# A change to a kernel

A Trainium2 kernel in raw Bass. Each change is traced through the code before it is run; then its result is given, and at the end why.

## The inputs

From the reference program:

~~~python
D_MODEL = 1024
BATCH = 1
SEQ = 1024
DEPTH = 1
HG_HEADS = 4
HG_DK = 128
HG_DV = 128
HG_WIDTH = HG_HEADS * HG_DK
HG_CHUNK = 64
DA_HEADS = 4
DA_HEAD = 64
DA_VDIM = 2 * DA_HEAD
DA_QK_WIDTH = DA_HEADS * 2 * DA_HEAD
DA_WIDTH = DA_HEADS * DA_VDIM
Q_BLOCK = 128
ROPE_THETA = 10000.0
N_GROUPS = 4
EXPERTS_PER_GROUP = 8
N_EXPERTS = N_GROUPS * EXPERTS_PER_GROUP
TOP_K = 2
D_FF_EXPERT = 512
MOE_BLOCK = 128
EPS = 1e-6
IN_COLS = 4 * HG_WIDTH + 2 * DA_QK_WIDTH + DA_WIDTH + 2 * D_MODEL
HEAD_DIM = 64
MIX_WIDTH = D_MODEL
A_HEADS = (MIX_WIDTH // 2) // HEAD_DIM
A_KV_HEADS = 2
A_GROUP = A_HEADS // A_KV_HEADS
B_HEADS = (MIX_WIDTH // 2) // HEAD_DIM
WINDOW = 128
BLOCK = 128
D_FF = 4 * D_MODEL
A_Q_W = A_HEADS * HEAD_DIM
A_KV_W = A_KV_HEADS * HEAD_DIM
B_W = B_HEADS * HEAD_DIM
IN_SPLITS = tuple(np.cumsum([A_Q_W, A_KV_W, A_KV_W, B_W, B_W, B_W]).tolist())
IN_WIDTH = A_Q_W + 2 * A_KV_W + 3 * B_W + B_HEADS
_drawn_inputs = setup_inputs
def setup_inputs(seed=0):
    out = dict(first_inputs(seed))
    for name, value in second_inputs(seed + 1).items():
        if name != "x":
            out[name + "_2"] = value
    return out
def setup_inputs(seed=0):
    import zlib
    import numpy as np
    out = dict(_drawn_inputs(seed))
    spreads = {}
    factors = {'hg_out_norm': 3.116,
     'b_router_group': 3.491,
     'attn_norm_g_2': 5.658,
     'q_norm_a_2': 8.0,
     'k_norm_a_2': 8.0,
     'sink_logits_2': 193.978,
     'q_norm_b_2': 8.0,
     'k_norm_b_2': 8.0,
     'mlp_norm_g_2': 3.506}
    for name, (base, spread) in spreads.items():
        noise = np.random.default_rng([zlib.crc32(name.encode()), seed]).standard_normal(out[name].shape)
        drawn = base * np.exp(spread * noise) if base else spread * noise
        out[name] = __import__('jax').numpy.asarray(drawn.astype(out[name].dtype))
    for name, factor in factors.items():
        out[name] = (out[name] * factor).astype(out[name].dtype)
    return out
~~~

## The kernel

This version passes the check below. Parts that the changes do not touch are left out, as marked.

~~~python
from contextlib import ExitStack
import math
import numpy as np
import concourse.bass as bass
import concourse.mybir as mybir
from concourse.alu_op_type import AluOpType as ALU
ACT = mybir.ActivationFunctionType
AX = mybir.AxisListType
F32, F32R, BF16, I32 = mybir.dt.float32, mybir.dt.float32r, mybir.dt.bfloat16, mybir.dt.int32
P = 128
S, D = 1024, 1024
NT, ND = S // P, D // P
N = 512
# ... lines 14 to 26 left out
HD, AH, AKV, BH = 64, 8, 2, 8
# ... lines 28 to 30 left out
RING = 4
def chain(eng, sem):
    n = [0]
    def done(ins):
        n[0] += 1
        ins.then_inc(sem, 1)
        return n[0]
    def then(ins):
        eng.wait_ge(sem, done(ins))
# ... lines 40 to 53 left out
class Env:
    def __init__(self, nc, ctx, dram):
        self.nc, self.ctx, self.d, self.nsem = nc, ctx, dram, 0
        base = (nc.sbuf_base + 31) // 32 * 32
        ctx.enter_context(nc.sbuf_tensor("arena", [P, 207 * KB // 4], F32))
        self.mem = Mem(nc, base)
        self.pair = [ctx.enter_context(nc.psum_tensor(f"banks{i}", [P, 2 * N], F32)) for i in range(4)]
        self.bank = [self.pair[i // 2][:, i % 2 * N:i % 2 * N + N] for i in range(8)]
# ... lines 62 to 73 left out
    def sem(self, name):
        self.nsem += 1
        self.sems.append(self.nc.alloc_semaphore(name=f"{name}_{self.nsem}"))
        return self.sems[-1]
# ... lines 78 to 86 left out
        self.sync, self.scalar, self.vector, self.tensor, self.ready = sync, scalar, vector, tensor, ready
class FirstColumns:
    BETWEEN = 3
    def __init__(self, v, w, cols, gain, raw_kb, hi_kb, lo_kb, gain_kb, small_kb, ready, free, link_name):
        at, sem = v.mem.at, v.sem
        self.v, self.w, self.gain, self.cols, self.ready, self.free = v, w, gain, cols, ready, free
# ... lines 93 to 101 left out
        self.link = sem(link_name)
# ... lines 103 to 159 left out
    def multiply(self, pe, t):
        rows_ = slice(t * P, (t + 1) * P)
        hi, lo, out = self.v.act_hi, self.v.act_lo, self.v.bank[t % 2][:, :]
        pe.wait_ge(self.act_lo_done, 2 * t + 2)
        if t >= 2:
            pe.wait_ge(self.free, t - 1)
        for k in range(ND):
            if t == 0:
                pe.wait_ge(self.lo_done, k + 1)
            pe.matmul(out, hi[:, k, rows_], self.hi[:, k, :], start=(k == 0), stop=False)
            pe.matmul(out, hi[:, k, rows_], self.lo[:, k, :], start=False, stop=False)
            mm = pe.matmul(out, lo[:, k, rows_], self.hi[:, k, :], start=False, stop=(k == ND - 1))
            if k == (self.BETWEEN if t else self.BETWEEN_FIRST) and t + 1 < NT:
                self.turn(pe, t + 1)
        mm.then_inc(self.ready, 1)
# ... lines 175 to 233 left out
class FirstOfBlock2(FirstColumns):
    SPARE = (38, 10)
    XS, SLOTS, BETWEEN_FIRST = 3, 3, FirstColumns.BETWEEN
    def __init__(self, v):
# ... lines 238 to 242 left out
        self.added, self.second_in = v.sem("added"), v.sem("second_row_in")
# ... lines 244 to 247 left out
    def sync(self, sp):
# ... lines 249 to 251 left out
        for t in range(1, NT):
            if t >= self.SLOTS:
                sp.wait_ge(self.added, t - self.SLOTS + 1)
            sp.dma_start(self.y[t % self.SLOTS][:, :, :], rows_of[t, :, 0:TOPK, :]).then_inc(self.rows_in[t], 16)
    def square(self, act, t):
        act.wait_ge(self.added, t + 1)
# ... lines 258 to 276 left out
    def vector(self, dve):
        _, then = chain(dve, self.link)
        def add(t):
            x = self.v.xres[:, t, :]
            for k in range(TOPK):
                dve.wait_ge(self.second_in if t == 0 and k else self.rows_in[t], 16)
                ins = dve.scalar_tensor_tensor(out=x, in0=self.y_row(t, k), scalar=self.v.e_w[:, k, t:t + 1], in1=x, op0=ALU.mult, op1=ALU.add)
                if k == 0:
                    then(ins)
            ins.then_inc(self.added, 1)
# ... lines 287 to 296 left out
    def __init__(self, kind, parts, cols, act, k, first, last, b0=0):
        self.kind, self.parts, self.cols, self.act, self.k = kind, parts, cols, act, k
        self.first, self.last, self.b0 = first, last, b0
        self.after = None
        self.units = NT if kind == "nat" else 2 * (cols // P)
class Ring:
    def __init__(self, v):
        self.v = v
        self.landed = [v.sem(f"w_landed{i}") for i in range(RING)]
# ... lines 306 to 321 left out
class LastColumns:
    XS = 4
    def __init__(self, v, w, gain, act, raw_kb, hi_kb, lo_kb, gain_kb, junk_kb, xs_kb, start, free, freed):
        at, sem = v.mem.at, v.sem
# ... lines 326 to 334 left out
        self.out_done, self.added, self.squared = sem("last_out"), sem("last_added"), sem("last_squared")
# ... lines 336 to 351 left out
    def multiply(self, pe, t):
        hi, lo = self.act
        rows_ = slice(t * P, (t + 1) * P)
        out = self.v.bank[t % 2][:, :]
        if t < 2:
            pe.wait_ge(self.free, self.freed + t + 1)
        else:
            pe.wait_ge(self.added, t - 1)
        for k in range(ND):
            if t == 0:
                pe.wait_ge(self.lo_done, k + 1)
            pe.matmul(out, hi[:, k, rows_], self.hi[:, k, :], start=(k == 0), stop=False)
            pe.matmul(out, hi[:, k, rows_], self.lo[:, k, :], start=False, stop=False)
            mm = pe.matmul(out, lo[:, k, rows_], self.hi[:, k, :], start=False, stop=(k == ND - 1))
        mm.then_inc(self.out_done, 1)
    def add(self, dve, t):
        dve.wait_ge(self.out_done, t + 1)
        x = self.v.xres[:, t, N:]
        dve.tensor_tensor(x, self.v.bank[t % 2], x, ALU.add).then_inc(self.added, 1)
    def square(self, act, t):
        act.wait_ge(self.added, t + 1)
# ... lines 373 to 403 left out
def dense_stage(v, tiles, dve_program, act_steps=None, act_after=None, sp_before=None, sp_steps=None, sems=None, prelude=None, tail=None, ring=None, head=None):
    nc, sem = v.nc, v.sem
    started = RING if ring else 0
    ring = ring or Ring(v)
    landed, hi_done, lo_done, used = ring.landed, ring.hi_done, ring.lo_done, sem("w_used")
    ready, free = sems
    act_steps, sp_steps = act_steps or {}, sp_steps or {}
    turns = [(tile, range(tile.units), n) for n, tile in enumerate(tiles)]
    with nc.Block() as block:
        @block.sync
        def _(sp):
            def load(sp, i):
                if i >= RING:
                    sp.wait_ge(lo_done, i - RING + 1)
                for ap, c0, c1 in turns[i][0].parts:
                    sp.dma_start(v.w_raw[:, i % RING, c0:c1], ap).then_inc(landed[i % RING], 16)
# ... lines 420 to 442 left out
        def _(act):
            def high(act, i):
                cols = turns[i][0].cols
                act.wait_ge(landed[i % RING], arrived[i])
                if i >= RING:
                    act.wait_ge(*spent[i - RING])
                act.activation(v.w_hi[:, i % RING, :cols], v.w_raw[:, i % RING, :cols], ACT.Copy).then_inc(hi_done, 1)
# ... lines 450 to 463 left out
        def _(pool):
            def low(pool, i):
                cols = turns[i][0].cols
                pool.wait_ge(hi_done, i + 1)
                pool.tensor_tensor(v.w_lo[:, i % RING, :cols], v.w_raw[:, i % RING, :cols],
                                   v.w_hi[:, i % RING, :cols].bitcast(F32), ALU.subtract).then_inc(lo_done, 1)
# ... lines 470 to 485 left out
        def _(pe):
            freed = [0] * 8
            banks = 0
# ... lines 489 to 496 left out
            for i, (tile, units, n) in enumerate(turns):
                pe.wait_ge(lo_done, i + 1)
                if tile.after:
                    pe.wait_ge(*tile.after)
                hi, lo = tile.act
                w_hi, w_lo = v.w_hi[:, i % RING, :tile.cols], v.w_lo[:, i % RING, :tile.cols]
                for u in units:
# ... lines 504 to 506 left out
                    if tile.kind == "nat":
                        t = slice(u * P, (u + 1) * P)
                        out = v.bank[b][:, :tile.cols]
                        prods = [(hi[:, tile.k, t], w_hi), (hi[:, tile.k, t], w_lo), (lo[:, tile.k, t], w_hi)]
                    else:
# ... lines 512 to 514 left out
                        prods = [(w_hi[:, c], hi[:, tile.k, t]), (w_hi[:, c], lo[:, tile.k, t]), (w_lo[:, c], hi[:, tile.k, t])]
# ... lines 516 to 521 left out
                    elif u == units[-1]:
                        mm.then_inc(used, 1)
            if tail:
                tail.tensor(pe)
def rows(w, k, c0, c1):
    return w[k * P:(k + 1) * P, c0:c1]
# ... lines 528 to 532 left out
        at, sem = v.mem.at, v.sem
# ... lines 534 to 591 left out
        at, sem = v.mem.at, v.sem
# ... lines 593 to 600 left out
        self.ready, self.read = sem("gate_ready"), sem("gate_read")
# ... lines 602 to 653 left out
def project1_stage(v):
    nc, at, sem, d = v.nc, v.mem.at, v.sem, v.d
# ... lines 656 to 670 left out
    ready, free = sem("bank_ready"), sem("bank_free")
    tables, link = sem("tables"), sem("dve_link")
# ... lines 673 to 707 left out
    def after(g, offset, f):
# ... lines 709 to 721 left out
        done, then = chain(dve, link)
# ... lines 723 to 728 left out
        def norm(name, heads, gain, before, meanwhile=None):
# ... lines 730 to 754 left out
def hgrn_stage(v):
    nc, at, sem, d = v.nc, v.mem.at, v.sem, v.d
# ... lines 757 to 772 left out
    consts, link, lb_exp, sig = sem("consts"), sem("dve_link"), sem("lb_exp"), sem("sig")
# ... lines 774 to 789 left out
    with nc.Block() as block:
# ... lines 791 to 805 left out
        def _(act):
# ... lines 807 to 817 left out
            def rows(h):
                for half in range(2):
                    n = 2 * h + half
                    act.wait_ge(tr_done, n + 1)
                    if h:
                        act.wait_ge(u_done, 2 * h)
                    act.activation(k_rows[:, 4 * half:4 * half + 4, :],
                                   v.bank[0][:, :].rearrange("p (t c) -> p t c", t=4), ACT.Copy).then_inc(rows_done, 1)
# ... lines 826 to 894 left out
        def _(dve):
# ... lines 896 to 935 left out
            def states(h, half):
                dve.wait_ge(u_done, 2 * h + half + 1)
                for c in range(8 * half, 8 * half + 8):
                    u = own_sum(c)
                    if c == 0:
                        if h:
                            dve.wait_ge(o_done, 2 * h)
                        ins = dve.tensor_copy(st[:, 0, :], u)
                    else:
                        dve.wait_ge(state_done, NCH * h + c)
                        ins = dve.scalar_tensor_tensor(out=st[:, c, :], in0=st[:, c - 1, :], scalar=dec[:, h % 2, c:c + 1], in1=u,
                                                       op0=ALU.mult, op1=ALU.add)
                    ins.then_inc(state_done, 1)
# ... lines 949 to 1001 left out
        def _(pe):
# ... lines 1003 to 1012 left out
            for h in range(HG_H):
# ... lines 1014 to 1042 left out
                for half in range(2):
# ... lines 1044 to 1047 left out
                    for tt in range(4 * half, 4 * half + 4):
                        pair = (2 * tt, 2 * tt + 1)
# ... lines 1050 to 1062 left out
        mm = pe.matmul(pair[:, c], q_both, k_both[:, c], start=False, stop=(c.stop < nk))
    return pe.matmul(pair[:, nk - P:nk], v.ident_bf[:, :], v.mask_bf[:, :], start=False, stop=True)
def diff_attention_stage(v):
    nc, at, sem, d = v.nc, v.mem.at, v.sem, v.d
# ... lines 1067 to 1085 left out
    link, lam_loaded, lam_dot, lam_exp = sem("dve_link"), sem("lam_loaded"), sem("lam_dot"), sem("lam_exp")
# ... lines 1087 to 1098 left out
    FIRST_FILL, FILL = 16, (20, 20, 18, 14, 9, 6, 4, 1)
    fills = [(FILL[i] // 2, FILL[i] - FILL[i] // 2) for i, _ in units]
    FIRST = 2 * HG_BLOCKS
    total = np.cumsum([FIRST_FILL] + [x for pair in fills for x in pair]).tolist()
# ... lines 1103 to 1110 left out
    with nc.Block() as block:
# ... lines 1112 to 1212 left out
        def _(dve):
# ... lines 1214 to 1248 left out
            for p, (i, h) in enumerate(units):
                nk = (i + 1) * P
                for j, a in enumerate(SIDES):
                    dve.wait_ge(scored, 2 * p + j + 1)
                    dve.tensor_reduce(nmax[:, p % 4, a:a + 1], v.pair[a][:, :nk], AX.X, ALU.max, negate=True).then_inc(maxed, 1)
# ... lines 1254 to 1340 left out
def turn_rows(v, chunk, order=None, load=None, gains=None, scale=None):
    nc, sem = v.nc, v.sem
# ... lines 1343 to 1345 left out
    scaled, link = sem("turn_scaled"), sem("turn_link")
# ... lines 1347 to 1388 left out
def branch_stage(v):
    nc, at, sem, d = v.nc, v.mem.at, v.sem, v.d
# ... lines 1391 to 1404 left out
    ready, free, link = sem("bank_ready"), sem("bank_free"), sem("dve_link")
# ... lines 1406 to 1409 left out
    used = []
# ... lines 1411 to 1437 left out
        done, then = chain(dve, link)
# ... lines 1439 to 1485 left out
def router_rows(v, last):
    at, sem, d = v.mem.at, v.sem, v.d
# ... lines 1488 to 1497 left out
    xT_done, logit, logit_read, link = sem("xT_done"), sem("logit"), sem("logit_read"), sem("dve_link")
# ... lines 1499 to 1574 left out
    at, sem = v.mem.at, v.sem
# ... lines 1576 to 1588 left out
def router_stage(v):
    nc, at, sem, d = v.nc, v.mem.at, v.sem, v.d
# ... lines 1591 to 1601 left out
    A = [at(f"route{i}", f + 31 + i, [P, NT * NE]) for i in range(12)]
    B = [at(f"small{i}", f + 43 + 0.25 * i, [P, NT * NE8]) for i in range(12)]
    cmp_ = at("cmp", f + 48, [P, NSLOT_BLK * NE])
    before = at("before", f + 57, [P, NT + 1, NE])
# ... lines 1606 to 1609 left out
    link = sem("dve_link")
# ... lines 1611 to 1617 left out
    with nc.Block() as block:
# ... lines 1619 to 1635 left out
        def _(dve):
# ... lines 1637 to 1664 left out
            dve.wait_ge(link, done(dve.memset(tmp[:, :], 0.0)))
# ... lines 1666 to 1681 left out
            dve.wait_ge(link, done(dve.memset(tmp[:, :], 0.0)))
            dve.tensor_tensor(A[3][:, :], A[1][:, :], A[2][:, :], ALU.add).then_inc(chosen, 1)
            dve.wait_ge(chosen, 1)
            for t in range(NT):
                ins = dve.tensor_tensor(before[:, t + 1, :], before[:, t, :], A[3][:, t * NE:(t + 1) * NE], ALU.add)
                if t < NT - 1:
                    then(ins)
                else:
                    ins.then_inc(chosen, 1)
# ... lines 1691 to 1752 left out
def experts_stage(v):
    nc, at, sem, d = v.nc, v.mem.at, v.sem, v.d
# ... lines 1755 to 1782 left out
    with nc.Block(no_gpsimd_drain=True) as block:
# ... lines 1784 to 1818 left out
        def _(pool):
            n_loops = loops(pool)
            def index(j, slots, count):
                pool.tensor_copy(idx[j][:, :], slots).then_inc(idx_set, 1)
                pool.wait_ge(idx_set, count)
                pool.sem_inc(idx_seen, 1)
# ... lines 1825 to 1832 left out
            def block_rows(i, p, more, count):
# ... lines 1834 to 1841 left out
                pool.sem_inc(y_seen, 1)
                index(2 + p, v.slots[:, bass.ds(b, 1), :].rearrange("p o c -> p (o c)"), count)
                pool.wait_ge(y_read, 2 * b + 4)
                pool.sem_inc(y_seen, 1)
# ... lines 1846 to 1913 left out
        def _(dve):
# ... lines 1915 to 1943 left out
            dve.sem_inc(hid_done, 1)
            dve.sem_inc(y_read, 2)
# ... lines 1946 to 1963 left out
        def _(pe):
# ... lines 1965 to 1975 left out
            def up(i, c, p, bank):
                half = c % 2
                pe.wait_ge(lo_done, PAIR * i + c + 1)
                for k in range(KD // 2):
                    cols, kk = slice(k * N, (k + 1) * N), half * KD // 2 + k
                    mm = three(bank[:, :], [x[:, kk, :] for x in xT[p]], [w[c % SLOTS][:, cols] for w in (hi, lo)], kk == 0, kk == KD - 1)
                mm.then_inc(w_used, 1)
# ... lines 1983 to 2055 left out
def project2_stage(v):
    nc, at, sem, d = v.nc, v.mem.at, v.sem, v.d
# ... lines 2058 to 2076 left out
    ready, free, link, tables = head.ready, head.free, sem("dve_link"), sem("tables")
# ... lines 2078 to 2083 left out
    def save_xres(sp):
        sp.wait_ge(head.added, NT)
# ... lines 2086 to 2105 left out
        done, then = chain(dve, link)
# ... lines 2107 to 2161 left out
    dense_stage(v, tiles, dve_program, steps, sp_before=load_tables, sp_steps={RING: [save_xres], 20: [load_attention]}, sems=(ready, free), head=head)
# ... lines 2163 to 2177 left out
def attention2_stage(v):
    nc, at, sem, d = v.nc, v.mem.at, v.sem, v.d
# ... lines 2180 to 2206 left out
    halves = [-(-u.width // N) for u in units]
# ... lines 2208 to 2212 left out
        before = min(7, starts[t] - starts[t - 1])
# ... lines 2214 to 2216 left out
    link, cum_ready, columns = sem("dve_link"), sem("cum_ready"), sem("columns")
# ... lines 2218 to 2232 left out
    with nc.Block() as block:
# ... lines 2234 to 2237 left out
        def _(act):
            def prepare(t, step):
                for b, bank in enumerate(staged(t, step)):
                    act.wait_ge(tr_ready, 2 * STEPS * t + 2 * step + b + 1)
                    heads = slice(4 * b, 4 * b + 4)
                    if step == 0:
                        moves = ((q_hi[t % 2][0:BAUG, heads, :], bank, slice(0, BAUG)), (q_both[t % 2][TOP, heads, :], bank, TOP))
                    elif step == 1:
                        moves = ((k_hi[0:BAUG, heads, tile(t)], bank, slice(0, BAUG)), (k_both[BOTTOM, heads, tile(t)], bank, TOP))
                    elif b == 0:
                        moves = tuple((qaT[g][r, :, :], bank, r) for g, r in enumerate((TOP, BOTTOM)))
                    else:
                        moves = ((kaT[:, tile(t)].rearrange("p (a t) -> p a t", t=P), bank[:, 0:P], slice(0, P)),)
# ... lines 2251 to 2260 left out
            for p, u in enumerate(units):
# ... lines 2262 to 2265 left out
                if u.window:
                    for a in range(HALF):
                        c = slice(a * u.keys, (a + 1) * u.keys)
                        act.activation(q[:, c], q[:, c], ACT.Exp, bias=nmax[:, s, a:a + 1], accum_out=sums[:, s, a:a + 1]).then_inc(exped, 1)
                    act.activation(snk[:, s, :], snk[:, s, :], ACT.Exp).then_inc(exped, 1)
                else:
# ... lines 2272 to 2275 left out
                    for a in range(u.n):
                        act.activation(q[:, a * u.keys:(a + 1) * u.keys], v.pair[p % 2][:, u.in_pair(a)], ACT.Exp, bias=nmax[:, s, a:a + 1],
# ... lines 2278 to 2283 left out
        def _(dve):
            done, then = chain(dve, link)
            def prepare(t, step):
                for b, bank in enumerate(staged(t, step)):
                    heads = slice(4 * b, 4 * b + 4)
# ... lines 2289 to 2292 left out
                    elif step == 1:
# ... lines 2294 to 2296 left out
            def turn_out(p):
                if halves[p] < 2:
# ... lines 2299 to 2304 left out
            def out(p):
# ... lines 2306 to 2314 left out
                else:
                    then(dve.reciprocal(inv[:, s, 0:u.n], sums[:, s, 0:u.n]))
                    made = v.out_b[:, u.i, u.h * HD:(u.h + u.n) * HD]
                    if u.n == 1:
                        dve.tensor_scalar(made, v.bank[6 + p % 2][:, 0:HD], inv[:, s, 0:1], None, ALU.mult).then_inc(weigh_read, 1)
                    else:
                        dve.tensor_tensor(made.rearrange("p (a d) -> p a d", d=HD), v.bank[6 + p % 2][:, 0:u.n * HD].rearrange("p (a d) -> p a d", d=HD),
# ... lines 2322 to 2324 left out
            total = v.bank[7][:, NT * BH:2 * NT * BH].rearrange("p (t h) -> p t h", h=BH)
# ... lines 2326 to 2332 left out
            for i in range(1, NT):
                then(dve.tensor_tensor(R[:, i, :, 0:i], R[:, i - 1, :, 0:i], total[:, i - 1, :].unsqueeze(2).broadcast_to([P, BH, i]), ALU.add))
# ... lines 2335 to 2341 left out
            for p, u in enumerate(units):
                dve.wait_ge(scored, p + 1)
                s, q = p % 4, probs[:, p % 3, :]
                if u.window:
# ... lines 2346 to 2350 left out
                    for a in range(HALF):
                        c = slice(a * u.keys, (a + 1) * u.keys)
                        ins = dve.tensor_tensor_reduce(q[:, c], v.pair[p % 2][:, c], alibi[u.g][:, a, 2 * P - u.keys:], 1.0, -3.0e38,
                                                       ALU.add, ALU.max, mraw[:, s, a:a + 1])
                        (done if a < HALF - 1 else then)(ins)
# ... lines 2356 to 2358 left out
                else:
                    kept = v.pair[p % 2][:, 0:u.n * u.apart].rearrange("p (a c) -> p a c", a=u.n)[:, :, 0:u.keys]
# ... lines 2361 to 2373 left out
        def _(pe):
# ... lines 2375 to 2377 left out
            def prepare(t, step):
                for b, bank in enumerate(staged(t, step)):
# ... lines 2380 to 2382 left out
                    elif b == 0:
# ... lines 2384 to 2386 left out
                    for a, x in enumerate(parts):
# ... lines 2388 to 2393 left out
            def scores(p):
# ... lines 2395 to 2401 left out
                elif p >= 2:
                    pe.wait_ge(exped, exped_upto[p - 1])
                pair, s = v.pair[p % 2], u.i % 2
                if u.window:
                    for a in range(HALF):
                        mm = pe.matmul(pair[:, a * u.keys:(a + 1) * u.keys], qaT[u.g][:, a, :], kaT[:, (u.i + 1) * P - u.keys:(u.i + 1) * P],
                                       start=True, stop=True)
                else:
                    for a in range(u.n):
                        h, own = u.h + a, pair[:, a * u.apart:a * u.apart + u.keys]
# ... lines 2412 to 2418 left out
            def turn(p):
# ... lines 2420 to 2427 left out
                if halves[p] > 1:
# ... lines 2429 to 2461 left out
def output2_stage(v):
    sem, d = v.sem, v.d
# ... lines 2464 to 2467 left out
    ready, free, x_in = sem("bank_ready"), sem("bank_free"), sem("x_in")
# ... lines 2469 to 2473 left out
        for t in range(NT):
            dve.wait_ge(ready, t + 1)
            x = v.xres[:, t, 0:N]
            dve.tensor_tensor(x, v.bank[t], x, ALU.add).then_inc(free, 1)
    last = LastColumns(v, d["w_out_2"], d["mlp_norm_g_2"], act, FREE, FREE + 16, FREE + 32, FREE + 48, FREE + 52, FREE + 56,
                       prelude.ready, free, 0)
    dense_stage(v, tiles, dve_program, sp_steps={RING: [load_x]}, sems=(ready, free), prelude=prelude, tail=mlp_rows(v, last, ready))
class Rounds:
# ... lines 2482 to 2487 stand in the diff
        at, sem, d = v.mem.at, v.sem, v.d
        self.v = v
        self.x = at("xT", ACTS, [P, ND, S])
        self.slot = [at(f"w_quarter{i}", kb, [P, 4, N]) for i, kb in enumerate((RINGS, RINGS + 8, RINGS + 16, FREE + 56))]
        self.a = [at(f"a_parts{i}", kb, [P, 2, 2, N], F32R) for i, kb in enumerate((FREE, ACTS + 32, ACTS + 40))]
        self.b = [at(f"b_parts{i}", kb, [P, 2, 2, N], F32R) for i, kb in enumerate((FREE + 8, ACTS + 48, ACTS + 56))]
        self.totals = at("totals", ACTS, [P, 4, 4, N])
        self.hid, self.sums = at("hid", FREE + 16, [P, ND, S]), at("sums", FREE + 48, [P, 4, N])
        self.landed = [sem(f"quarter_landed{i}") for i in range(4)]
        self.a_landed, self.stored = [sem(f"a_landed{i}") for i in range(self.RING)], [sem(f"a_stored{i}") for i in range(self.RING)]
        self.a_added, self.b_added = sem("a_added"), sem("b_added")
        self.a_hi, self.b_hi, self.a_lo, self.b_lo = sem("a_hi"), sem("b_hi"), sem("a_lo"), sem("b_lo")
        self.used, self.ready = sem("parts_used"), sem("bank_ready")
        self.copied, self.summed, self.joined = sem("copied"), sem("summed"), sem("joined")
        self.rectified, self.squared = sem("rectified"), sem("squared")
        self.slots = [{"11": 0, "12": 1, "22": 2, "21": 3}]
        for r in range(1, self.COUNT):
            p = self.slots[-1]
            self.slots.append({"11": p["22"], "12": p["12"], "22": p["21"], "21": p["11"]})
        self.loads = [[sum(1 for q in self.slots[:r + 1] for x in q.values() if x == n) for n in range(4)] for r in range(self.COUNT)]
        self.n_a_added, self.n_b_added, self.n_a_made = [0], [0], [0]
        for q in range(self.COUNT * self.PARTS):
            r, p, _ = self.of(q)
            made = self.makes_a(r)
            self.n_a_added.append(self.n_a_added[-1] + (made and self.A[p][0] == "S"))
            self.n_b_added.append(self.n_b_added[-1] + (self.B[p][0] == "T"))
            self.n_a_made.append(self.n_a_made[-1] + made)
        self.n_copied, self.n_summed = [0], [0]
        for g in range(self.COUNT * self.PRODUCTS):
            by_act = self.copies(g)
            self.n_copied.append(self.n_copied[-1] + 2 * by_act)
            self.n_summed.append(self.n_summed[-1] + 2 * (not by_act))
    def of(self, q):
        return q // self.PARTS, q % self.PARTS // 2, q % 2
    def up(self, r):
        return r % 2 == 0
    def makes_a(self, r):
# ... lines 2525 to 2537 stand in the diff
    def total(self, p, h):
        return self.totals[:, self.SUMMED_APART.index(p), 2 * h:2 * h + 2, :]
    def rows(self, name, h):
        t, n = int(name[0]) - 1, int(name[1]) - 1
        return self.v.xres[:, 4 * t + 2 * h:4 * t + 2 * h + 2, n * N:(n + 1) * N]
    def weights(self, r, name, h):
        return self.slot[self.slots[r][name]][:, 2 * h:2 * h + 2, :]
    def a_source(self, q):
        r, p, h = self.of(q)
        return self.sums[:, 2 * h:2 * h + 2, :] if self.A[p][0] == "S" else self.quarter(self.x if r == 0 else self.hid, self.A[p], h)
    def b_source(self, q):
        r, p, h = self.of(q)
# ... lines 2550 to 2554 left out
        if r:
            eng.wait_ge(self.squared, 8 * (r // 2) + 2 * self.DONE_ORDER.index(name) + h + 1)
    def load(self, sp, r, name):
        d, (k, n) = self.v.d, (int(name[0]) - 1, int(name[1]) - 1)
        c = r // 2 * D
        if self.up(r):
            w = d["w_up_2"][k * N:(k + 1) * N, c + n * N:c + (n + 1) * N]
        else:
# ... lines 2563 to 2568 stand in the diff
            act.wait_ge(*self.spent(q - self.RING))
        if self.B[p][0] == "T":
            act.wait_ge(self.b_added, self.n_b_added[q + 1])
        else:
            self.wait_weights(act, r, self.B[p])
        act.activation(self.b[q % self.RING][:, :, 0, :], self.b_source(q), ACT.Copy).then_inc(self.b_hi, 1)
    def a_high(self, act, q):
        r, p, h = self.of(q)
        if not self.makes_a(r):
            return
        if q >= self.RING:
            act.wait_ge(*self.spent(q - self.RING))
        if self.RING <= q < self.RING + self.PARTS:
            act.wait_ge(self.stored[q % self.RING], 16 * (q // self.RING))
# ... lines 2583 to 2586 left out
        act.activation(self.a[q % self.RING][:, :, 0, :], self.a_source(q), ACT.Copy).then_inc(self.a_hi, 1)
    def b_low(self, dve, q):
        x = self.b[q % self.RING]
        dve.wait_ge(self.b_hi, q + 1)
        dve.tensor_tensor(x[:, :, 1, :], self.b_source(q), x[:, :, 0, :].bitcast(F32), ALU.subtract).then_inc(self.b_lo, 1)
    def a_low(self, dve, q):
        if self.makes_a(self.of(q)[0]):
            x = self.a[q % self.RING]
            dve.wait_ge(self.a_hi, self.n_a_made[q + 1])
            dve.tensor_tensor(x[:, :, 1, :], self.a_source(q), x[:, :, 0, :].bitcast(F32), ALU.subtract).then_inc(self.a_lo, 1)
    def b_add(self, dve, q):
        r, p, h = self.of(q)
# ... lines 2599 to 2601 left out
        left, right = {"T1": ("12", "11"), "T2": ("22", "11"), "T3": ("22", "12"), "T4": ("21", "11")}[name]
        self.wait_weights(dve, r, left)
        self.wait_weights(dve, r, right)
        dve.wait_ge(self.b_lo, q - 1)
        out = self.b_source(q)
        dve.tensor_tensor(out, self.weights(r, left, h), out, ALU.subtract).then_inc(self.b_added, 1)
    def a_add(self, dve, q):
        r, p, h = self.of(q)
        name = self.A[p]
        if name[0] != "S" or not self.makes_a(r):
# ... lines 2612 to 2614 left out
        dve.wait_ge(self.a_lo, self.n_a_made[q - 1])
        if name == "S1":
            for part in ("21", "22"):
                self.wait_squared(dve, r, part, h)
            ins = dve.tensor_tensor(out, self.quarter(x, "21", h), self.quarter(x, "22", h), ALU.add)
        elif name == "S2":
            self.wait_squared(dve, r, "11", h)
            ins = dve.tensor_tensor(out, out, self.quarter(x, "11", h), ALU.subtract)
        elif name == "S4":
            self.wait_squared(dve, r, "12", h)
            ins = dve.tensor_tensor(out, self.quarter(x, "12", h), out, ALU.subtract)
        else:
            ins = dve.tensor_tensor(out, self.quarter(x, "11", h), self.quarter(x, "21", h), ALU.subtract)
        ins.then_inc(self.a_added, 1)
def mlp_rows(v, last, ready):
    sem = v.sem
    made = sem("xT_made")
# ... lines 2632 to 2641 left out
    def scalar(act):
        def copy(t):
            for h in range(2):
                act.wait_ge(last.turned, 2 * t + h + 1)
                act.activation(part(w.x, t, h), bank(t, h), ACT.Copy).then_inc(made, 1)
        last.high(act)
        for t in range(NT):
# ... lines 2649 to 2651 left out
            if t == 4:
                act.wait_ge(last.lo_done, ND)
                w.b_high(act, 0)
                act.wait_ge(made, 2 * 4)
# ... lines 2656 to 2659 left out
    def vector(dve):
        _, then = chain(dve, sem("dve_link"))
        for t in range(NT):
            last.add(dve, t)
            last.norm(dve, then, t)
            if t == 5:
                dve.wait_ge(last.lo_done, ND)
                w.b_low(dve, 0)
                w.a_low(dve, 0)
    def tensor(pe):
        for t in range(NT):
# ... lines 2671 to 2682 stand in the diff
        at = 2 * p + 4 - (w.up(r) and p >= 5)
        (copies_at if w.copies(g) else sums_at).setdefault(r * PARTS + at, []).append(g)
        if w.up(r) and p >= 3:
            rectified_at.setdefault(r * PARTS + (11, 12, 13, 15)[p - 3], []).append(g)
    def hidden(name, h):
        return w.quarter(w.hid, name, h)
    def squares(g):
        return 8 * (g // PRODUCTS // 2) + 2 * w.DONE_ORDER.index(w.C[g % PRODUCTS])
    with nc.Block() as block:
        @block.sync
        def _(sp):
            w.load(sp, 0, "21")
            for r in range(w.COUNT):
                for i in range(PARTS):
                    q = r * PARTS + i
                    kept = d["x_parts"][i]
                    if r == 0:
                        sp.wait_ge(w.a_lo, q + 1)
                        sp.dma_start(kept, w.a[q % RING_][:, :, :, :].bitcast(F32)).then_inc(w.stored[q % RING_], 16)
                    elif w.up(r):
                        if r == 2 and i == 0:
                            for n in range(RING_):
                                sp.wait_ge(w.stored[n], 16 * len(range(n, PARTS, RING_)))
                        sp.wait_ge(*w.spent(q - RING_))
                        sp.dma_start(w.a[q % RING_][:, :, :, :].bitcast(F32), kept).then_inc(w.a_landed[q % RING_], 16)
                    if r + 1 < w.COUNT and i in (10, 13):
                        sp.wait_ge(w.b_lo, r * PARTS + (10 if i == 10 else 14))
                        for name in (("11", "12") if i == 10 else ("22", "21")):
                            w.load(sp, r + 1, name)
        @block.scalar
        def _(act):
# ... lines 2714 to 2719 stand in the diff
                    act.activation(dst, w.banks(g, h), ACT.Copy).then_inc(w.copied, 1)
            def rectify(g):
                p = g % PRODUCTS
                for h in range(2):
                    if p < 5:
                        act.wait_ge(w.joined, 4 * (g // PRODUCTS // 2) + 2 * (p - 3) + h + 1)
                    else:
                        act.wait_ge(w.summed, w.n_summed[g] + h + 1)
# ... lines 2728 to 2741 left out
            for i, name in enumerate(w.DONE_ORDER):
                t, n = int(name[0]) - 1, int(name[1]) - 1
                for h in range(2):
                    act.wait_ge(finished, 2 * i + h + 1)
                    t0 = 4 * t + 2 * h
                    act.dma_start(d["out"][t0 * P:(t0 + 2) * P, n * N:(n + 1) * N].rearrange("(t p) c -> p t c", p=P),
                                  w.rows(name, h)).then_inc(out_stored, 16)
            act.wait_ge(out_stored, 16 * 8)
        @block.vector
        def _(dve):
            done, then = chain(dve, link)
            def add_up(g, sem=None):
                r, p = divmod(g, PRODUCTS)
                for h in range(2):
                    dve.wait_ge(w.ready, 4 * g + 2 * h + 2)
                    if w.up(r):
                        out = hidden(w.C[p] if p != 2 and p != 4 else "21", h)
                        x = hidden({2: "11", 3: "22", 4: "21", 5: "11", 6: "21"}[p], h)
                        if p in (2, 3):
                            dve.wait_ge(w.copied, w.n_copied[r * PRODUCTS + p - 2] + h + 1)
                    else:
# ... lines 2763 to 2768 stand in the diff
                        dve.wait_ge(w.joined, 4 * (r // 2) + (2 if p == 4 else 4))
                    dve.tensor_tensor(out, w.banks(g, h), x, ALU.add).then_inc(w.summed, 1)
                if w.up(r) and p in (3, 4):
                    for h in range(2):
# ... lines 2773 to 2805 stand in the diff
            def late(q):
                r, p, h = w.of(q)
                return not w.up(r) and p == 1 and h == 0
            for q in range(LAST):
                if late(q):
                    adds(q)
                if q + 1 < LAST and not late(q + 1):
                    adds(q + 1)
                if q:
                    w.b_low(dve, q)
# ... lines 2816 to 2863 stand in the diff
    loaded, made = v.sem("constants"), v.sem("constants_bf")
    with nc.Block() as block:
        @block.sync
        def _(sp):
            sp.dma_start(v.ident[:, :], d["ident"]).then_inc(loaded, 16)
            sp.dma_start(v.mask_f[:, :], d["mask"]).then_inc(loaded, 16)
        @block.vector
        def _(dve):
            dve.wait_ge(loaded, 32)
            dve.tensor_copy(v.ident_bf[:, :], v.ident[:, :]).then_inc(made, 1)
            dve.tensor_copy(v.mask_bf[:, :], v.mask_f[:, :]).then_inc(made, 1)
def program(nc, dram, out, until=99, dump=None):
    with ExitStack() as ctx:
        d = dict(dram)
        for name, shape, dt in (("gateT", (2, ND, P, S), F32), ("hog", (S, HG_W), F32), ("o_hg", (S, HG_W), F32),
                                ("dq", (S, DA_W), F32), ("dk", (S, DA_W), F32), ("dv", (S, DA_W), F32), ("xn", (S, D), F32),
                                ("y", (TOPK * S, D), F32), ("xres", (S, D), F32), ("x_parts", (Rounds.PARTS, P, 2, 2, N), F32)):
# ... lines 2881 to 2886 left out
        for n, stage in enumerate(stages):
# ... lines 2888 to 2923 left out
def layout(inputs):
    out = {}
    for name, a in inputs.items():
# ... lines 2927 to 2929 left out
        elif name not in ("hg_lb",) and a.shape[0] == 1:
# ... lines 2931 to 2945 left out
~~~

## The check

Each version is built for the chip and then run in the instruction-level simulator with its race detector on. The run must end, and the outputs must be finite and agree with the reference within bounds. A version can fail by a data race, a semaphore race, a deadlock, NaN or inf, wrong values, a read of memory that it has not written, or a refusal by the build. The simulator fills memory that was never written with NaN and refuses most reads of bytes that still belong to an earlier tile. The race detector takes semaphore waits and drains, with what follows from them, as order. Queue order serves between TensorE's matmuls and transposes, except in the row-tile case below; on another engine it does not order a compute instruction's write after an earlier compute instruction's read, whatever the distance. It also counts as data races, when nothing orders them, two engines on one PSUM bank and 32-partition quadrant, reads included; two matmuls from different row tiles of one tiling mode into one bank and quadrant; and two Pool instructions in which different Q7 cores both read or both write the same 16 partitions, the cores being counted from each operand's start partition. A wait on an engine's compute instruction covers its earlier compute instructions. Most reads of SBUF or PSUM bytes last written under another tensor's name are refused, padding included.

## Change 1, to the kernel above

~~~diff
--- before.py
+++ after.py
@@ -2482,6 +2482,7 @@
     A, B, C = ("11", "S1", "S2", "S4", "S3", "12", "22"), ("11", "T1", "T2", "22", "T3", "21", "T4"), ("11", "22", "12", "12", "22", "11", "21")
     SUMMED_APART = (0, 1, 2, 4)
     PARTS, RING, PRODUCTS = 14, 3, 7
+    PAIRS = ((3, 0), (1, 2))
     COUNT = 2 * DFF // D
     DONE_ORDER = ("12", "22", "11", "21")
     def __init__(self, v):
@@ -2525,13 +2526,13 @@
         return r == 0 or not self.up(r)
     def copies(self, g):
         r, p = divmod(g, self.PRODUCTS)
-        return p in ((0, 1) if self.up(r) else self.SUMMED_APART if r == 1 else ())
+        return p in ((0, 1) if self.up(r) else self.SUMMED_APART if r == 1 else (0, 1) if r == self.COUNT - 1 else ())
     def spent(self, q):
         return (self.ready, 4 * (q // 2 + 1)) if q % 2 else (self.used, q // 2 + 1)
     def read(self, g, h):
         return (self.copied, self.n_copied[g] + h + 1) if self.copies(g) else (self.summed, self.n_summed[g] + h + 1)
     def banks(self, g, h):
-        return self.v.pair[2 * (g % 2) + h].rearrange("p (u c) -> p u c", c=N)
+        return self.v.pair[self.PAIRS[g % 2][h]].rearrange("p (u c) -> p u c", c=N)
     def quarter(self, x, name, h):
         t, k = int(name[0]) - 1, int(name[1]) - 1
         return x[:, 4 * k + 2 * h:4 * k + 2 * h + 2, t * N:(t + 1) * N]
@@ -2563,6 +2564,31 @@
             w = d["w_down_2"][c + k * N:c + (k + 1) * N, n * N:(n + 1) * N]
         i = self.slots[r][name]
         sp.dma_start(self.slot[i][:, :, :], w.rearrange("(k p) c -> p k c", p=P)).then_inc(self.landed[i], 16)
+    def multiply(self, pe, g, u, q, j, start, stop):
+        a, b, s = self.a[q % self.RING], self.b[q % self.RING], slice(u * P, (u + 1) * P)
+        out = self.v.bank[2 * self.PAIRS[g % 2][u // 2] + u % 2][:, :]
+        if self.up(g // self.PRODUCTS):
+            prods = [(b[:, j, 0, s], a[:, j, 0, :]), (b[:, j, 0, s], a[:, j, 1, :]), (b[:, j, 1, s], a[:, j, 0, :])]
+        else:
+            prods = [(a[:, j, 0, s], b[:, j, 0, :]), (a[:, j, 0, s], b[:, j, 1, :]), (a[:, j, 1, s], b[:, j, 0, :])]
+        for n, (left, right) in enumerate(prods):
+            mm = pe.matmul(out, left, right, start=(start and n == 0), stop=(stop and n == 2))
+        return mm
+    def wait_parts(self, pe, q):
+        r = self.of(q)[0]
+        if self.makes_a(r):
+            pe.wait_ge(self.a_lo, self.n_a_made[q + 1])
+        else:
+            pe.wait_ge(self.a_landed[q % self.RING], 16 * sum(1 for x in range(q + 1) if not self.makes_a(self.of(x)[0]) and x % self.RING == q % self.RING))
+        pe.wait_ge(self.b_lo, q + 1)
+    def first_part(self, pe, added):
+        self.wait_parts(pe, 0)
+        for u in range(4):
+            if u >= 2:
+                pe.wait_ge(added, NT - 3 + u)
+            for j in range(2):
+                mm = self.multiply(pe, 0, u, 0, j, j == 0, False)
+        mm.then_inc(self.used, 1)
     def b_high(self, act, q):
         r, p, _ = self.of(q)
         if q >= self.RING:
@@ -2671,12 +2697,13 @@
             last.multiply(pe, t)
             if t:
                 last.turn(pe, t - 1, made)
+        w.first_part(pe, last.added)
         last.turn(pe, NT - 1, made)
     return Tail(sync, scalar, gpsimd, vector, tensor)
 def mlp_stage(v):
     nc, d, w = v.nc, v.d, v.mlp
     PARTS, RING_, PRODUCTS, LAST = w.PARTS, w.RING, w.PRODUCTS, w.COUNT * w.PARTS
-    out_stored, finished, link = v.sem("out_stored"), v.sem("finished"), v.sem("dve_link")
+    out_stored, finished, folded, link = v.sem("out_stored"), v.sem("finished"), v.sem("folded"), v.sem("dve_link")
     copies_at, rectified_at, sums_at = {}, {}, {}
     for g in range(w.COUNT * PRODUCTS):
         r, p = divmod(g, PRODUCTS)
@@ -2714,6 +2741,8 @@
             def copy(g):
                 r, p = divmod(g, PRODUCTS)
                 act.wait_ge(w.a_lo, w.n_a_made[r * PARTS])
+                if r == w.COUNT - 1:
+                    act.wait_ge(folded, 1)
                 for h in range(2):
                     act.wait_ge(w.ready, 4 * g + 2 * h + 2)
                     dst = hidden(w.C[p], h) if w.up(r) else w.total(p, h)
@@ -2763,6 +2792,12 @@
                         out = x = w.total(p, h) if p in w.SUMMED_APART else w.rows(w.C[p], h)
                         if p in w.SUMMED_APART:
                             dve.wait_ge(w.copied, w.n_copied[2 * PRODUCTS])
+                        if r == w.COUNT - 1:
+                            dve.wait_ge(link, made["folded"])
+                            if p in (2, 4):
+                                x = w.total(p - 2, h)
+                            if p == 2:
+                                dve.wait_ge(w.copied, w.n_copied[g])
                     if w.n_summed[g]:
                         dve.wait_ge(w.summed, w.n_summed[g])
                     if w.up(r) and p >= 4:
@@ -2773,33 +2808,56 @@
                         dve.wait_ge(w.summed, w.n_summed[g] + h + 1)
                         x = hidden(w.C[p], h)
                         dve.tensor_tensor(x, hidden("21", h), x, ALU.add).then_inc(w.joined, 1)
-            def finish():
+            def halves(name):
+                return [w.rows(name, h) for h in range(2)]
+            def join(x, y, after=(), into=None):
+                for n in after:
+                    dve.wait_ge(link, n)
+                for h in range(2):
+                    ins = dve.tensor_tensor(x[h], x[h], y[h], ALU.add)
+                    if into:
+                        ins.then_inc(into, 1)
+                    else:
+                        n = done(ins)
+                return n
+            p1, p5, p6, p7 = ([w.total(p, h) for h in range(2)] for p in w.SUMMED_APART)
+            x11, x12, x21, x22 = (halves(name) for name in ("11", "12", "21", "22"))
+            made = {}
+            def fold(i):
+                dve.wait_ge(w.summed, w.n_summed[(w.COUNT - 2) * PRODUCTS - (i < 2)])
+                if i == 1:
+                    made["u2"] = join(p6, p1)
+                    join(x11, p1)
+                elif i == 3:
+                    made["u3"] = join(p7, p6, [made["u2"]])
+                    made["x12"] = join(x12, p6)
+                elif i == 4:
+                    made["x12"] = join(x12, p5, [made["x12"]])
+                    made["x22"] = join(x22, p5)
+                elif i == 6:
+                    made["x22"] = join(x22, p7, [made["x22"], made["u3"]])
+                    made["folded"] = join(x21, p7)
+                    dve.wait_ge(link, made["folded"])
+                    dve.sem_inc(folded, 1)
+            def last_joins(i):
                 final = (w.COUNT - 1) * PRODUCTS
-                p1, p5, p6, p7 = ([w.total(p, h) for h in range(2)] for p in w.SUMMED_APART)
-                x11, x12, x21, x22 = ([w.rows(name, h) for h in range(2)] for name in ("11", "12", "21", "22"))
-                def join(x, y):
-                    for h in range(2):
-                        n = done(dve.tensor_tensor(x[h], x[h], y[h], ALU.add))
-                    return n
-                def finished_by(x, y):
-                    for h in range(2):
-                        dve.tensor_tensor(x[h], x[h], y[h], ALU.add).then_inc(finished, 1)
-                dve.wait_ge(w.summed, w.n_summed[final + 5])
-                join(p6, p1)
-                n = join(x12, p5)
-                dve.wait_ge(link, n)
-                finished_by(x12, p6)
-                join(p7, p6)
-                n = join(x22, p5)
-                dve.wait_ge(link, n)
-                finished_by(x22, p7)
-                join(x21, p7)
-                n = join(x11, p1)
-                dve.wait_ge(link, n)
-                for p, x in ((5, x11), (6, x21)):
-                    for h in range(2):
-                        dve.wait_ge(w.ready, 4 * (final + p) + 2 * h + 2)
-                        dve.tensor_tensor(x[h], w.banks(final + p, h), x[h], ALU.add).then_inc(finished, 1)
+                if i == 9:
+                    dve.wait_ge(w.summed, w.n_summed[final + 3])
+                    join(x11, p1)
+                    made["x22"] = join(x22, p5)
+                elif i == 11:
+                    dve.wait_ge(w.summed, w.n_summed[final + 4])
+                    n = join(x12, p5)
+                    join(x12, p6, [n], finished)
+                elif i == 13:
+                    dve.wait_ge(w.summed, w.n_summed[final + 5])
+                    join(x22, p7, [made["x22"]], finished)
+                    n = join(x21, p7)
+                    dve.wait_ge(link, n)
+                    for p, x in ((5, x11), (6, x21)):
+                        for h in range(2):
+                            dve.wait_ge(w.ready, 4 * (final + p) + 2 * h + 2)
+                            dve.tensor_tensor(x[h], w.banks(final + p, h), x[h], ALU.add).then_inc(finished, 1)
             def adds(q):
                 w.b_add(dve, q)
                 w.a_add(dve, q)
@@ -2816,48 +2874,36 @@
                     w.a_low(dve, q)
                 for g in sums_at.get(q, ()):
                     add_up(g)
-            finish()
+                if q // PARTS == w.COUNT - 2:
+                    fold(q % PARTS)
+                elif q // PARTS == w.COUNT - 1:
+                    last_joins(q % PARTS)
         @block.tensor
         def _(pe):
-            def multiply(g, u, q, j, start, stop):
-                a, b, s = w.a[q % RING_], w.b[q % RING_], slice(u * P, (u + 1) * P)
-                out = v.bank[4 * (g % 2) + u][:, :]
-                if w.up(g // PRODUCTS):
-                    prods = [(b[:, j, 0, s], a[:, j, 0, :]), (b[:, j, 0, s], a[:, j, 1, :]), (b[:, j, 1, s], a[:, j, 0, :])]
-                else:
-                    prods = [(a[:, j, 0, s], b[:, j, 0, :]), (a[:, j, 0, s], b[:, j, 1, :]), (a[:, j, 1, s], b[:, j, 0, :])]
-                for n, (left, right) in enumerate(prods):
-                    mm = pe.matmul(out, left, right, start=(start and n == 0), stop=(stop and n == 2))
-                return mm
-            def wait_parts(q):
-                r = w.of(q)[0]
-                if w.makes_a(r):
-                    pe.wait_ge(w.a_lo, w.n_a_made[q + 1])
-                else:
-                    pe.wait_ge(w.a_landed[q % RING_], 16 * sum(1 for x in range(q + 1) if not w.makes_a(w.of(x)[0]) and x % RING_ == q % RING_))
-                pe.wait_ge(w.b_lo, q + 1)
             final = w.COUNT * PRODUCTS - 1
             for g in range(final):
                 for h in range(2):
                     q = 2 * g + h
-                    wait_parts(q)
+                    if q == 0:
+                        continue
+                    w.wait_parts(pe, q)
                     for j in range(2):
                         for u in range(4):
                             if h == 0 and j == 0 and u % 2 == 0 and g >= 2:
                                 pe.wait_ge(*w.read(g - 2, u // 2))
-                            mm = multiply(g, u, q, j, h == 0 and j == 0, h == 1 and j == 1)
+                            mm = w.multiply(pe, g, u, q, j, h == 0 and j == 0, h == 1 and j == 1)
                             if h == 1 and j == 1:
                                 mm.then_inc(w.ready, 1)
                     if h == 0:
                         mm.then_inc(w.used, 1)
             for h in range(2):
-                wait_parts(2 * final + h)
+                w.wait_parts(pe, 2 * final + h)
             for u in range(4):
                 if u % 2 == 0:
                     pe.wait_ge(*w.read(final - 2, u // 2))
                 for h in range(2):
                     for j in range(2):
-                        mm = multiply(final, u, 2 * final + h, j, h == 0 and j == 0, h == 1 and j == 1)
+                        mm = w.multiply(pe, final, u, 2 * final + h, j, h == 0 and j == 0, h == 1 and j == 1)
                 mm.then_inc(w.ready, 1)
 def constants_stage(v):
     nc, d = v.nc, v.d
~~~

### Trace

1. The diff in order.
   - `PAIRS = ((3, 0), (1, 2))` is new.
   - `copies` adds products 0 and 1 of the last round.
   - `banks` indexes `pair` through `PAIRS`.
   - `multiply`, `wait_parts` and `first_part` become methods. `first_part` runs in the tail of the previous stage, on a[0], b[0], `used` and `added`.
   - `mlp_rows` calls it before `last.turn(pe, NT - 1, made)`.
   - Semaphore `folded` is new, and ACT's `copy` waits on it.
   - `add_up` gets last-round sources.
   - `finish` becomes `fold` and `last_joins`.
   - The PE loop skips q = 0.

2. Bank map. Even g uses pair 3 (banks 6, 7) for u 0, 1 and pair 0 (banks 0, 1) for u 2, 3. Odd g uses banks 2, 3, 4, 5. In `multiply`, `2 * PAIRS[g % 2][u // 2] + u % 2` gives 6, 7, 0, 1 and 2, 3, 4, 5, the same as `banks(g, h)` with h = u // 2. Reuse is guarded by `w.read(g - 2, u // 2)`, which has the same parity and half. Closed.

3. Can `first_part` overwrite banks 0 and 1 before they are read? `last.multiply` uses bank t % 2, so t = 6 is in bank 0 and t = 7 in bank 1. `added` reaches 7 after DVE reads t = 6 and 8 after t = 7. The waits are `NT - 3 + u`, which is 7 for u = 2 (bank 0) and 8 for u = 3 (bank 1). They match.

4. Banks 6 and 7 were read by output2's `dve_program` (`v.bank[t]`, incrementing `free`). `first_part` waits for `b_lo >= 1`. That comes from DVE's `b_low(dve, 0)` at t == 5, later on the same engine than those adds, and a wait on it covers them.

5. Do the last transposes and ACT's copies use banks 6 and 7? `bank(t, h)` in `mlp_rows` and `turn` are in omitted lines. What is printed shows the new map placing g = 0 on 6, 7, 0, 1, and turn 7 issued after `first_part`. If turns stay in 2 to 5, the partial sum opened there survives until q = 1, because a transpose's `first_mm` clears only its own bank. The deciding lines are left out, so this remains a residual doubt.

6. Deadlock in the tail? PE has issued `last.multiply` for t = 7 and turn 6 before `first_part`. DVE's b_low(0) and a_low(0) need ACT's `b_high` at t == 4, which needs `made` 8 from turns 0 to 3. DVE add 7 needs `out_done` 8, already issued. Turn 7 is not needed by any of these. No cycle.

7. Operands of the first part. b[0] and a[0] high parts are written by ACT. DVE waited `b_hi` and `a_hi` before the low parts, so `a_lo >= 1` and `b_lo >= 1` cover all four. Start is true for j = 0, n = 0 and stop is false. In the MLP loop, q = 1 has h = 1, so start is false and it accumulates. `used` is posted once in `first_part` and `continue` skips the second post, so `spent(0)` = (used, 1) and later counts hold. `used` is made in the same constructor as `b_lo`, which already crosses the stages.

8. Counts. COUNT = 8, and the last round r = 7 has g = 49 to 55, with `final` = 49 in `last_joins`. `n_copied` and `n_summed` follow `copies`. For g = 49 and 50, ACT copies to total(0) and total(1) at q = 102 and 104. DVE sums g = 51, 52, 53 at i = 8, 10, 12. g = 54 and 55 would fall at q = 112 and 114, beyond the loop, and `last_joins` handles them.

9. Does `fold` wait for something DVE issues later? Round 6 covers q = 84 to 97. g = 40 is summed at q = 84 (i = 0), and g = 41 at q = 86 (i = 2), before fold(2). For i < 2 the wait is `n_summed[41]`, covering g up to 40; for i >= 2 it is `n_summed[42]`. Both are already issued. At i = 1 only p1, p6 and x11 are touched, whose last writers are g = 35, 37 and 40. Ordered.

10. Fold chain.
    - i = 1: p6 += p1, x11 += p1.
    - i = 3: after `u2`, p7 += p6, x12 += p6.
    - i = 4: after `x12`, x12 += p5; x22 += p5.
    - i = 6: after `x22` and `u3`, x22 += p7; x21 += p7.
    
    This equals the removed `finish`: x12 gets p1+p6+p5, x22 gets p1+p6+p7+p5, x21 gets p1+p6+p7 and x11 gets p1. Each read after write has a link wait. `join` with `into` returns `n`, which could be unbound, but both such calls pass a non-empty `after`, so the name is set.

11. ACT overwriting totals. `copy` in r = 7 waits for `folded >= 1`. That is posted by `dve.sem_inc` after `dve.wait_ge(link, made["folded"])`, the last link value of the folds, so every fold read of total(0) and total(1) is complete. Fold(6) is at q = 90, before q = 102, and needs nothing from round 7. The sequencer increment is safe because the explicit completion wait precedes it; the Trainium skill's PSUM page warns about such an increment without one.

12. Last-round sums.
    - p = 2: out total(2) = banks + total(0). It waits for `copied >= n_copied[51]`, covering all four new copies, giving the new U2.
    - p = 4: out total(4) = banks + total(2), with `summed >= n_summed[53]` covering g = 51, giving U3.
    - p = 3: x12 += banks after the link wait on the folds.
    
    Old total contents are not added again. The operands are one PSUM and one SBUF, legal for VectorE.

13. `last_joins`.
    - i = 9: `n_summed[52]` covers g = 51. x11 += p1 and x22 += p5, both fresh through the `copied` wait in step 12.
    - i = 11: `n_summed[53]` covers g = 52. x12 += p5, then after link x12 += p6, posting `finished` 1, 2.
    - i = 13: `n_summed[54]` covers g = 53. x22 += p7 posts 3, 4. x21 += p7, then link wait n, which also covers the x11 join at i = 9. Then x11 and x21 add banks of 54 and 55, posting 5 to 8.
    
    The order is 12, 22, 11, 21, as `DONE_ORDER` states. Values agree with step 10.

14. PE reuse at the end. g = 51 and 52 wait `read(49)` and `read(50)`, which are `copied` counts from ACT. g = 55 waits `read(53)`, a `summed` count posted at i = 12. ACT's copies need only `ready` and `folded`. No cycle.

15. Weighing. No printed line gives a race, deadlock or value fault. The riskiest new access is the early write of banks 6, 7, 0, 1 in `first_part`. It is closed for 0 and 1 by `pe.wait_ge(added, NT - 3 + u)` and for 6 and 7 by the `b_lo` wait, apart from the unseen bank choice of the turns. The other new overwrite, of the totals, is closed by `act.wait_ge(folded, 1)`. The forecast is a pass.

Verdict before the run: it passes the check (chance of passing: 82 in 100).

### Result

The version passed the check. It also gave the right result on a Trainium2 chip.

## Why change 1 passed

A near version failed with a data race:

~~~text
RaceCondition: Single-core race (core 0)
READ(xres_6_54) without proper synchronization with prior op WRITE(xres_6_54) which is DVE instruction #2418, but this READ is only synchronized with DVE instructions through #2417.
Prior Instruction I-19014 : DVE TensorTensor wait:S[summed_307]>=60 out=[dt.float32@xres_6_54_set:[[8192, 128], [1024, 2], [1, 512]]] in=[dt.float32@banks3_set:[[1024, 128], [1, 1024]], dt.float32@xres_6_54_set:[[8192, 128], [1024, 2], [1, 512]]] op=AluOpType.add  update:S[summed_307]++1
[cut]
~~~

From that version to this one:

~~~diff
--- before.py
+++ after.py
@@ -2825,5 +2825,5 @@
             made = {}
             def fold(i):
-                dve.wait_ge(w.summed, w.n_summed[(w.COUNT - 2) * PRODUCTS - (2 if i < 2 else 0)])
+                dve.wait_ge(w.summed, w.n_summed[(w.COUNT - 2) * PRODUCTS - (i < 2)])
                 if i == 1:
                     made["u2"] = join(p6, p1)
~~~

The fold most easily breaks at `join(x11, p1)` in `fold(1)`, because `x11` still receives sums from the preceding down round. In that round, g = 40 is product 5, and `C[5]` is "11", so `add_up(40)` writes `x11`. It runs at q = 84, one turn before `fold(1)` at q = 85. Both are on VectorE, where the Trainium skill says that the pipeline flush does not make a same-engine read after write safe, so a semaphore wait must cover both halves.

This version waits for `n_summed[42 - 1]`. Recounting gives `n_summed[40]` = 10 + 6 + 10 + 14 + 10 + 10 = 60 and `n_summed[41]` = 62, so both increments of g = 40 are required. Product 41 writes `x21` at q = 86, which `fold(1)` does not touch. From i = 2 on, the wait is `n_summed[42]` = 64.

The near version waited for only 60 in `fold(1)`. The message's prior write waits for `summed_307` >= 60, which is `dve.wait_ge(w.summed, w.n_summed[g])` for g = 40, and reads `banks3`, which is `PAIRS[0][0]`, so h = 0. It increments `summed` after that point, and the unsynchronized read of `xres_6_54` is likely the first half of `join(x11, p1)`. The two extra counts remove exactly this race.

The trace in hindsight. The forecast was right. Step 9 decided it: it gave `n_summed[41]` "covering g up to 40" and g = 40 as the last writer of `x11`, which is the pair in the near version's message. Two steps are false in a detail, though their conclusions hold. Step 6 says that `b_high` needs `made` 8, but `w.b_high(act, 0)` stands before `act.wait_ge(made, 2 * 4)` and follows `act.wait_ge(last.lo_done, ND)`; the wait on `made` can only serve what comes after it. Step 14 says that ACT's copies need only `ready` and `folded`, but `copy` also waits for `w.a_lo` at `w.n_a_made[r * PARTS]`, which for the last round is a count that VectorE posts in the rounds before it, so no cycle arises. The recounts of banks 6, 7, 0, 1, of the `added` waits 7 and 8, of the sums at q = 106, 108 and 110, and of the eight `finished` increments agree with the code. Step 5 rested on left-out lines for the bank choice of the turns. The result settles that doubt for this build, without printing the lines. Step 6 also passes over left-out lines around ACT's part preparation in the tail, and the completed run settles that as well.

To carry over. When joins are moved from the end of a VectorE program to between its sums, list for each early join the last product that wrote each operand, and check that the cumulative semaphore count includes both halves of that product, even though it is on the same engine.
